# A change to a kernel

A Trainium2 kernel in Tile. Each change is traced through the code before it is run; then its result is given, and at the end why.

## The inputs

From the reference program:

~~~python
D_MODEL = 1024
BATCH = 1
SEQ = 256
DEPTH = 2
N_MIXERS = 2
N_HEADS = 16
HEAD_DIM = D_MODEL // N_HEADS
MOBA_BLOCK = 256
MOBA_TOPK = 3
Q_CHUNK = 64
CONV_WIDTH = 31
D_FF = 2816
N_SUB = 3
N_ATTN = (DEPTH + 1) // 2
N_CONV = DEPTH // 2
EPS = 1e-6
kernel_name = "moba_conformer_conv_hybrid_adaln"
_drawn_inputs = setup_inputs
def setup_inputs(seed: int = 0) -> dict:
    key = jax.random.key(seed)
    ks = jax.random.split(key, 24)
    D = D_MODEL
    nrm = lambda k, shape, fan_in: jax.random.normal(k, shape, jnp.float32) * (fan_in ** -0.5)
    small = lambda k, shape, s: jax.random.normal(k, shape, jnp.float32) * s
    return {
        "x": jax.random.normal(ks[0], (BATCH, SEQ, D), jnp.float32),
        "c": jax.random.normal(ks[1], (BATCH, D), jnp.float32),
        "norm_g": 1.0 + small(ks[2], (DEPTH, N_SUB, D), 0.02),
        "ada_w": nrm(ks[3], (DEPTH, D, N_SUB * 3 * D), D),
        "ada_b": small(ks[4], (DEPTH, N_SUB * 3 * D), 0.02),
        "ffn_w_in": nrm(ks[5], (DEPTH, 2, D, 2 * D_FF), D),
        "ffn_w_out": nrm(ks[6], (DEPTH, 2, D_FF, D), D_FF),
        "attn_w_qkv": nrm(ks[7], (N_ATTN, D, 3 * N_HEADS * HEAD_DIM), D),
        "attn_g_q": 1.0 + small(ks[8], (N_ATTN, HEAD_DIM), 0.02),
        "attn_g_k": 1.0 + small(ks[9], (N_ATTN, HEAD_DIM), 0.02),
        "attn_w_o": nrm(ks[10], (N_ATTN, N_HEADS * HEAD_DIM, D), N_HEADS * HEAD_DIM),
        "conv_w_pw1": nrm(ks[11], (N_CONV, D, 2 * D), D),
        "conv_b_pw1": small(ks[12], (N_CONV, 2 * D), 0.02),
        "conv_w_dw": nrm(ks[13], (N_CONV, CONV_WIDTH, D), CONV_WIDTH),
        "conv_b_dw": small(ks[14], (N_CONV, D), 0.02),
        "conv_ln_g": 1.0 + small(ks[15], (N_CONV, D), 0.02),
        "conv_ln_b": small(ks[16], (N_CONV, D), 0.02),
        "conv_w_pw2": nrm(ks[17], (N_CONV, D, D), D),
        "conv_b_pw2": small(ks[18], (N_CONV, D), 0.02),
    }
def setup_inputs(seed=0):
    import zlib
    import numpy as np
    out = dict(_drawn_inputs(seed))
    spreads = {}
    factors = {'norm_g': 3.196,
     'attn_g_q': 8.0,
     'attn_g_k': 8.0,
     'conv_b_pw1': 8.0,
     'conv_b_dw': 6.927,
     'conv_ln_g': 8.0,
     'conv_ln_b': 8.0,
     'conv_b_pw2': 5.934}
    for name, (base, spread) in spreads.items():
        noise = np.random.default_rng([zlib.crc32(name.encode()), seed]).standard_normal(out[name].shape)
        drawn = base * np.exp(spread * noise) if base else spread * noise
        out[name] = __import__('jax').numpy.asarray(drawn.astype(out[name].dtype))
    for name, factor in factors.items():
        out[name] = (out[name] * factor).astype(out[name].dtype)
    return out
~~~

## The kernel

This version passes the check below. Parts that the changes do not touch are left out, as marked.

~~~python
from contextlib import ExitStack
import concourse.bass as bass
import concourse.tile as tile
from concourse import mybir
from concourse.masks import make_identity
from concourse._compat import with_exitstack
F32 = mybir.dt.float32
F32R = mybir.dt.float32r
AF = mybir.ActivationFunctionType
ALU = mybir.AluOpType
AX = mybir.AxisListType
P = 128
D = 1024
T = 256
KT = D // P
DFF = 2816
NC = DFF // 256
H = 16
CW = 31
EPS = 1e-6
RAW = 6
RING = 6
PUMP = (1.75, 1.8, 1.65, 1.6, 1.6, 1.75)
AHEAD = (1, 2, 1, 1, 1, 1)
PUMP_LOOP = 5
IDLE_START = 20
IDLE_SUMS = 4
IDLE_FIRST = 12
MASKED = 1e30
class Unit:
    def __init__(self, parts, uses=2):
        self.parts, self.uses = parts, uses
        self.hi = self.lo = None
        self.ready = 0
class Vec:
    def __init__(self, layer, sub, kind):
        self.layer, self.sub, self.kind = layer, sub, kind
        self.base = (sub * 3 + kind) * D
        self.acc = self.out = None
        self.phase = 0
class Trunk:
    def __init__(self, ctx, tc, a):
        self.tc, self.nc, self.a = tc, tc.nc, a
        def pool(name, bufs=1, **kw):
            return ctx.enter_context(tc.tile_pool(name=name, bufs=bufs, **kw))
        self.const = pool("const")
        self.rawp = pool("rawp", RAW)
        self.hlp = pool("hlp", RING)
        self.keep = pool("keep")
        self.two = pool("two", 2)
        self.ps = pool("ps", 1, space=bass.MemoryType.PSUM)
        self.vecs = {(l, s, k): Vec(l, s, k) for l in range(2) for s in range(3) for k in range(3)}
# ... lines 53 to 57 left out
    def plan(self):
        a, V = self.a, self.vecs
        stream = []
        def pair_unit(w, c0, n, u):
            nk = 1024 // n
            width = DFF if w.shape[1] == 2 * DFF else D
            rows = w[u * nk * P : (u + 1) * nk * P, :].rearrange("(k p) n -> p k n", p=P)
            view = lambda s: (lambda x: x.rearrange("p (k s n) -> p k s n", s=2, n=n)[:, :, s, :])
            return Unit([([rows[:, :, c : c + n]], view(s)) for s, c in enumerate((c0, c0 + width))])
        def early_unit(w, c0, u):
            rows = w[u * 512 : (u + 1) * 512, :].rearrange("(k p) n -> p k n", p=P)
            return Unit([
                ([rows[:, 2 * s : 2 * s + 2, c : c + 256] for c in (c0, c0 + DFF)], half(s)) for s in range(2)
            ])
        def half(s):
            return lambda x: x[:, s * 1024 : s * 1024 + 1024]
        def col_unit(w, c0, u):
            rows = w[u * 512 : (u + 1) * 512, c0 : c0 + 512].rearrange("(k p) n -> p k n", p=P)
            return Unit([([rows[:, 2 * s : 2 * s + 2, :]], half(s)) for s in range(2)])
        def row_unit(w, j):
            rows = w[j * 256 : (j + 1) * 256, :].rearrange("(k p) n -> p k n", p=P)
            return Unit([([rows[:, s : s + 1, :]], half(s)) for s in range(2)])
        def put(u):
            for s in range(2):
                stream.append(("w", u, s))
        def ada(phase, *keys):
            for key in keys:
                V[key].phase = phase
            return [e for key in keys for half in range(2) for e in ada_half(key, half)]
        def ada_half(key, half):
            return [("a", V[key], 2 * q, 2, half * 512, 512) for q in range(4)]
        def weave(main, entries, start):
            done = 0
            for i, u in enumerate(main):
                put(u)
                if i >= start:
                    want = -(-len(entries) * (i + 1 - start) // (len(main) - 2 - start))
                    stream.extend(entries[done:want])
                    done = want
        def ffn(l, f):
            win, wout = a["ffn_w_in"][l, f], a["ffn_w_out"][l, f]
            return {
                "up": [[pair_unit(win, c * 256, 256, u) for u in range(2)] for c in range(NC)],
                "down": [row_unit(wout, c) for c in range(NC)],
            }
        def ffn_order(p, c0):
            o = []
            for c in range(c0, NC):
                o += p["up"][c] + ([p["down"][c - 1]] if c else [])
            return o + [p["down"][NC - 1]]
        p0 = ffn(0, 0)
# ... lines 109 to 128 left out
        w1, w2 = a["conv_w_pw1"][0], a["conv_w_pw2"][0]
        pw1 = [pair_unit(w1, b * P, P, 0) for b in range(KT)]
        for u in pw1[4:]:
            u.uses = 1
# ... lines 133 to 138 left out
        self.stream = stream
        self.units = [e[1] for e in stream if e[0] == "w" and e[2] == 0]
        self.raws = []
        self.taken = self.split = self.high = 0
    def issue(self):
        if len(self.raws) == len(self.stream):
            return
        e = self.stream[len(self.raws)]
        raw = self.rawp.tile([P, 1024], F32, name="raw", tag="raw")
        if e[0] == "w":
            srcs = e[1].parts[e[2]][0]
        else:
            _, vec, k0, nk, c0, n = e
            w = self.a["ada_w"][vec.layer].rearrange("(p k) n -> p k n", k=KT)
            srcs = [w[:, k0 : k0 + nk, vec.base + c0 : vec.base + c0 + n]]
        m = len(srcs)
        for i, src in enumerate(srcs):
            dst = raw.rearrange("p (k s n) -> p k s n", s=m, n=src.shape[2])[:, :, i, :]
            self.nc.sync.dma_start(dst, src)
        self.raws.append(raw)
    def step(self, eng=None):
        nc = self.nc
        if self.taken == len(self.stream):
            return False
        e, raw = self.stream[self.taken], self.raws[self.taken]
        if e[0] == "w":
            if self.high <= self.taken and not self.high_part(self.taken):
                return False
            u, s = e[1], e[2]
            hi, lo = (u.parts[s][1](x) for x in (u.hi, u.lo))
            raw = self.like(raw, hi)
            (eng or nc.vector).tensor_tensor(lo, raw, hi.bitcast(F32), op=ALU.subtract)
            u.ready += 1
        else:
            if e[1].phase != self.phase:
                return False
            self.ada_fold(raw, *e[1:])
        self.taken += 1
        self.issue()
        self.high = max(self.high, self.taken)
        while self.high < min(self.taken + AHEAD[self.phase], len(self.raws)) and self.high_part(self.high):
            pass
        return True
    def high_part(self, i):
        e = self.stream[i]
        if e[0] == "w":
            u, s = e[1], e[2]
            if s == 0:
                if self.split >= RING and self.units[self.split - RING].uses:
                    return False
                u.hi = self.hlp.tile([P, 2048], F32R, name="whi", tag="whi")
                u.lo = self.hlp.tile([P, 2048], F32R, name="wlo", tag="wlo")
                self.split += 1
            hi = u.parts[s][1](u.hi)
            self.nc.scalar.activation(hi, self.like(self.raws[i], hi), AF.Copy)
        self.high = i + 1
        return True
    @staticmethod
    def like(raw, view):
        return raw if len(view.shape) == 2 else raw.rearrange("p (k n) -> p k n", k=view.shape[1])
    def need(self, unit, part=1):
        while unit.ready <= part:
            if not self.step():
                raise RuntimeError("the ring is too small for this order")
    def block(self):
        self.run_sums()
        self.credit += self.quota
        while self.credit >= 1:
            self.credit -= 1
            if not self.step():
                self.credit = 0
    def take(self, n=None):
        self.quota = PUMP[self.phase] if n is None else n
    def ada_fold(self, raw, vec, k0, nk, c0, n):
        nc = self.nc
        raw = raw.rearrange("p (k n) -> p k n", n=n)
        if k0 == 0:
            if sum(job[1] == self.column_sum for job in self.sums) > 1:
                self.run_sums(True)
            vec.acc = self.fp.tile([P, n], F32, name="acc", tag="acc", bufs=2)
        dst = vec.acc
        for i in range(nk):
            k = k0 + i
            if k == 0:
                nc.vector.tensor_scalar(dst, raw[:, i, :], self.sc[:, k : k + 1], None, op0=ALU.mult)
            else:
                nc.vector.scalar_tensor_tensor(
                    dst, raw[:, i, :], self.sc[:, k : k + 1], dst, op0=ALU.mult, op1=ALU.add
                )
        if vec.kind == 2 and k0 == 4 and c0 == 0:
            vec.out = self.two.tile([P, D], F32, name="gate", tag="gate")
            nc.sync.dma_start(
                vec.out, self.a["ada_b"][vec.layer : vec.layer + 1, vec.base : vec.base + D].to_broadcast([P, D])
            )
        if k0 + nk == KT:
            if vec.kind < 2:
                self.sums.append([3, self.column_sum, vec, dst, c0])
                return
            while any(job[1] == self.row_sum for job in self.sums):
                self.run_sums(True)
            ah = self.fp.tile([P, 512], F32R, name="ah", tag="ah", bufs=1)
            al = self.fp.tile([P, 512], F32R, name="al", tag="al", bufs=1)
            nc.vector.tensor_copy(ah, dst)
            nc.vector.tensor_tensor(al, dst, ah.bitcast(F32), op=ALU.subtract)
            self.sums.append([3, self.row_sum, vec, ah, al, c0])
    def run_sums(self, force=False):
        for job in self.sums:
            job[0] -= 1
        while self.sums and (force or self.sums[0][0] < 0):
            _, f, *args = self.sums.pop(0)
            f(*args)
    def row_sum(self, vec, ah, al, c):
        nc = self.nc
        ps = self.bank("m")
        nc.tensor.matmul(ps, self.ones, ah, start=True, stop=False)
        nc.tensor.matmul(ps, self.ones, al, start=False, stop=True)
        g = vec.out[:, c : c + 512]
        nc.vector.tensor_tensor(g, ps, g, op=ALU.add)
    def column_sum(self, vec, acc, c):
        nc = self.nc
        ps = self.bank("m")
        for i in range(4):
            nc.tensor.matmul(ps[:, i : i + 1], acc[:, i * P : i * P + P], self.one, start=True, stop=True)
        self.finish(vec, ps[:, 0:4], c)
    def finish(self, vec, src, c, n=4):
        nc = self.nc
        if vec.out is None:
            vec.out = self.const.tile([P, KT], F32, name=f"mod{vec.layer}{vec.sub}{vec.kind}")
        k0 = c // P
        o = vec.out[:, k0 : k0 + n]
        r = (vec.sub * 3 + vec.kind) * KT + k0
        nc.vector.tensor_tensor(o, src, self.abT[vec.layer][:, r : r + n], op=ALU.add)
        if vec.kind == 1:
            g = (vec.layer * 3 + vec.sub) * KT + k0
            nc.vector.scalar_tensor_tensor(o, o, 1.0, self.cols[:, g : g + n], op0=ALU.add, op1=ALU.mult)
    def start(self):
        nc, a, const = self.nc, self.a, self.const
        self.mhalf = const.tile([P, KT], F32, name="mhalf")
        nc.vector.memset(self.mhalf, -0.5)
        self.one = const.tile([P, 1], F32, name="one")
        nc.vector.memset(self.one, 1.0)
        warm = const.tile([P, KT], F32, name="warm")
        nc.scalar.activation(warm, self.mhalf, AF.Silu)
        self.sc = const.tile([P, KT], F32, name="sc")
        nc.sync.dma_start(self.sc, a["c"][0].rearrange("(p k) -> p k", k=KT))
        self.x = [self.keep.tile([P, D], F32, name=f"x{t}") for t in range(2)]
        self.hh = self.keep.tile([P, KT, T], F32R, name="hh")
        self.hl = self.keep.tile([P, KT, T], F32R, name="hl")
        rows = [self.fp.tile([n, P], F32, name="rows", tag="sg", bufs=2) for n in (48, 42)]
        ab = [self.fp.tile([72, P], F32, name="ab", tag="g", bufs=3) for l in range(2)]
        nc.scalar.dma_start(rows[0], a["norm_g"].rearrange("l s (k n) -> (l s k) n", n=P))
        nc.scalar.dma_start(ab[0], a["ada_b"][0].rearrange("(k n) -> k n", n=P))
        for i in range(RAW):
            if i == 2:
                nc.sync.dma_start(self.x[0], a["x"][0, 0:P, :])
            if i == 3:
                nc.sync.dma_start(self.x[1], a["x"][0, P:T, :])
            self.issue()
        self.ident = const.tile([P, P], F32, name="ident")
        make_identity(nc, self.ident)
        self.ones = const.tile([P, P], F32R, name="ones")
        nc.vector.memset(self.ones.bitcast(F32), 1.0)
        nc.gpsimd.dma_start(ab[1], a["ada_b"][1].rearrange("(k n) -> k n", n=P))
        r = 0
        self.col = {}
        for name, ap in (
            ("b1", a["conv_b_pw1"].rearrange("o (k n) -> (o k) n", n=P)),
            ("bdw", a["conv_b_dw"].rearrange("o (k n) -> (o k) n", n=P)),
            ("lng", a["conv_ln_g"].rearrange("o (k n) -> (o k) n", n=P)),
            ("lnb", a["conv_ln_b"].rearrange("o (k n) -> (o k) n", n=P)),
            ("gq", a["attn_g_q"]), ("gq", a["attn_g_q"]), ("gk", a["attn_g_k"]), ("gk", a["attn_g_k"]),
        ):
            n, w = ap.shape
            if w == P:
                nc.gpsimd.dma_start(rows[1][r : r + n, :], ap)
                self.col[name] = 48 + r
                r += n
            elif name not in self.col:
                nc.gpsimd.dma_start(rows[1][r : r + 1, 0:64], ap)
                self.col[name] = 48 + r
            else:
                nc.gpsimd.dma_start(rows[1][r : r + 1, 64:P], ap)
                r += 1
        nc.scalar.activation(self.sc, self.sc, AF.Silu)
        self.cols = const.tile([P, 96], F32, name="cols")
        self.abT = [const.tile([P, 72], F32, name=f"abT{l}") for l in range(2)]
        junk = self.bank("y")
        def idle(n):
            for _ in range(n):
                nc.tensor.matmul(junk, self.ones, self.ones.unsqueeze(1).to_broadcast([P, 4, P]), start=True, stop=True)
        idle(IDLE_START)
        pt = self.bank("y")
        nc.tensor.transpose(pt[:, 0:48], rows[0], self.ident[:48, :48])
        nc.tensor.transpose(pt[:, P : P + 72], ab[0], self.ident[:72, :72])
        self.ss[0] = self.two.tile([P, 2], F32, name="ss0", tag="ss0")
        self.ss[1] = self.two.tile([P, 2], F32, name="ss1", tag="ss1")
        up = self.p[0]["up"]
        def constants():
            pt = self.bank("m")
            nc.tensor.transpose(pt[:, 0:42], rows[1], self.ident[:42, :42])
            nc.tensor.transpose(pt[:, P : P + 72], ab[1], self.ident[:72, :72])
            nc.scalar.activation(self.cols[:, 48:90], pt[:, 0:42], AF.Copy)
            nc.scalar.activation(self.abT[1], pt[:, P : P + 72], AF.Copy)
            gq, gk = self.col["gq"], self.col["gk"]
            nc.vector.tensor_scalar(
                self.gqk, self.gqk, self.cols[:, gq : gq + 1], self.cols[:, gk : gk + 1], op0=ALU.mult, op1=ALU.mult
            )
        def need(c, q):
            self.need(up[c][q // 2], q % 2)
        def turn(q, fold):
            fin = self.early_sum(q, *fold, idle)
            ps = self.early_transposes(q)
            if not q:
                idle(IDLE_FIRST)
            if q:
                need(0, q)
                fin()
            else:
                fin()
                need(0, q)
            put = self.early_turn(q, ps)
            need(min(q, 1), q)
            put()
            need(1, q)
        fold = self.early_fold(0)
        nc.vector.tensor_copy(self.cols[:, 0:48], pt[:, 0:48])
        nc.vector.tensor_copy(self.abT[0], pt[:, P : P + 72])
        for t in range(2):
            self.square(t, 0), self.square(t, 1)
        for t in range(2):
            self.rms(t, (0,))
        turn(0, fold)
        def lead(U):
            for q in range(4):
                for c in range(2):
                    U(0, c, q), U(1, c, q)
                    if q == 3:
                        self.block()
                need(2, q)
                if q < 3:
                    fold = self.early_fold(q + 1)
                    if q == 1:
                        self.scaled(0, 1), self.scaled(1, 1)
                    turn(q + 1, fold)
                U(0, 2, q), U(1, 2, q)
            constants()
        return lead
    def early_fold(self, q):
        nc = self.nc
        accs = []
        for e in range(3):
            raw = self.raws[self.taken].rearrange("p (k n) -> p k n", k=4)
            if e != 1:
                acc = self.fp.tile([P, 512], F32, name="acc", tag="acc", bufs=2)[:, 0:256]
                accs.append(acc)
            for i in range(4):
                k = 4 * (e % 2) + i
                if k == 0:
                    nc.vector.tensor_scalar(acc, raw[:, i, :], self.sc[:, k : k + 1], None, op0=ALU.mult)
                else:
                    nc.vector.scalar_tensor_tensor(
                        acc, raw[:, i, :], self.sc[:, k : k + 1], acc, op0=ALU.mult, op1=ALU.add
                    )
            self.taken += 1
            self.issue()
        last = self.raws[self.taken].rearrange("p (k n) -> p k n", k=4)
        self.taken += 1
        self.high = max(self.high, self.taken)
        return accs, last
    def early_sum(self, q, accs, last, idle):
        nc = self.nc
        ps = self.bank("m")
        for j, acc in enumerate(accs):
            if j and not q:
                idle(IDLE_SUMS)
            for i in range(2):
                cs, o = slice(i * P, i * P + P), ps[:, 2 * j + i : 2 * j + i + 1]
                for k in range(4 * j):
                    nc.tensor.matmul(o, last[:, k, cs], self.sc[:, 4 + k : 5 + k], start=k == 0, stop=False)
                nc.tensor.matmul(o, acc[:, cs], self.one, start=j == 0, stop=True)
        self.issue()
        def fin():
            for j, kind in enumerate((1, 0)):
                self.finish(self.vecs[0, 0, kind], ps[:, 2 * j : 2 * j + 2], q * 256, 2)
        return fin
    def early_transposes(self, q):
        ps = self.bank("m")
        for i in range(2):
            for t in range(2):
                c = (q % 2) * 256 + i * P
                o = (2 * i + t) * P
                self.nc.tensor.transpose(ps[:, o : o + P], self.zs[t, q // 2][:, c : c + P], self.ident)
        return ps
    def early_turn(self, q, ps):
        nc = self.nc
        S, B = self.vecs[0, 0, 1].out, self.vecs[0, 0, 0].out
        hf = self.two.tile([P, 4, P], F32, name="hf", tag="hf")
        h = hf.rearrange("p (i t) n -> p i (t n)", i=2)
        hi, lo = (x[:, 2 * q : 2 * q + 2, :] for x in (self.hh, self.hl))
        for i in range(2):
            k = 2 * q + i
            nc.scalar.activation(
                h[:, i, :], ps[:, i * T : i * T + T], AF.Identity, scale=S[:, k : k + 1], bias=B[:, k : k + 1]
            )
        nc.scalar.activation(hi, h, AF.Copy)
        return lambda: nc.vector.tensor_tensor(lo, h, hi.bitcast(F32), op=ALU.subtract)
    def residual(self, t, y, gate, f, last=False):
        nc, x = self.nc, self.x[t]
        if not last:
            self.ss[t] = self.two.tile([P, 2], F32, name=f"ss{t}", tag=f"ss{t}")
        for o, n in ((0, 512), (512, 256), (768, 256)) if last else ((0, 512), (512, 512)):
            s, h = slice(o, o + n), o // 512
            tmp = self.two.tile([P, 512], F32, name="tmp", tag="tmp", bufs=1)[:, 0:n]
            nc.vector.scalar_tensor_tensor(
                tmp, y[h][:, o % 512 : o % 512 + n], f, gate[:, s], op0=ALU.mult, op1=ALU.mult
            )
            nc.vector.tensor_tensor(x[:, s], x[:, s], tmp, op=ALU.add)
            if last:
                nc.sync.dma_start(self.a["out"][0, t * P : (t + 1) * P, s], x[:, s])
            else:
                self.square(t, h)
        if not last:
            self.rms(t)
    def square(self, t, h):
        sq = self.two.tile([P, 512], F32, name="sq", tag="sq", bufs=1)
        self.nc.scalar.activation(
            sq, self.x[t][:, h * 512 : h * 512 + 512], AF.Square, accum_out=self.ss[t][:, h : h + 1]
        )
    def rms(self, t, halves=(0, 1)):
        nc, ss = self.nc, self.ss[t]
        v = self.two.tile([P, 1], F32, name=f"v{t}", tag=f"v{t}")
        r = self.rs[t] = self.two.tile([P, 1], F32, name=f"r{t}", tag=f"r{t}")
        nc.vector.scalar_tensor_tensor(v, ss[:, 0:1], EPS * D, ss[:, 1:2], op0=ALU.add, op1=ALU.add)
        nc.gpsimd.tensor_tensor(r, v, self.mhalf[:, 0:1], op=ALU.pow)
        for h in halves:
            self.scaled(t, h)
    def scaled(self, t, h):
        z = self.zs[t, h] = self.two.tile([P, 512], F32, name="z", tag="z", bufs=3)
        self.nc.vector.tensor_scalar(
            z, self.x[t][:, h * 512 : h * 512 + 512], self.rs[t], float(D) ** 0.5, op0=ALU.mult, op1=ALU.mult
        )
    def turn(self, t, l, s):
        hf = [self.modulate(t, l, s, h) for h in range(2)]
        for h in range(2):
            self.put_h(t, h, hf[h])
    def modulate(self, t, l, s, h):
        nc = self.nc
        S, B = self.vecs[l, s, 1].out, self.vecs[l, s, 0].out
        z = self.zs[t, h]
        ps = self.bank("m")
        for i in range(4):
            nc.tensor.transpose(ps[:, i * P : i * P + P], z[:, i * P : i * P + P], self.ident)
        hf = self.two.tile([P, 4, P], F32, name="hf", tag="hf")
        for i in range(4):
            k = 4 * h + i
            src = ps[:, i * P : i * P + P]
            if h == 0:
                nc.vector.tensor_scalar(hf[:, i, :], src, S[:, k : k + 1], B[:, k : k + 1], op0=ALU.mult, op1=ALU.add)
            else:
                nc.scalar.activation(hf[:, i, :], src, AF.Identity, scale=S[:, k : k + 1], bias=B[:, k : k + 1])
        return hf
    def put_h(self, t, h, hf):
        nc = self.nc
        hi = self.hh[:, 4 * h : 4 * h + 4, t * P : t * P + P]
        lo = self.hl[:, 4 * h : 4 * h + 4, t * P : t * P + P]
        nc.scalar.activation(hi, hf, AF.Copy)
        nc.vector.tensor_tensor(lo, hf, hi.bitcast(F32), op=ALU.subtract)
    def mm3(self, out, lh, ll, rh, rl, start, stop):
        nc = self.nc
        nc.tensor.matmul(out, lh, rh, start=start, stop=False)
        nc.tensor.matmul(out, lh, rl, start=False, stop=False)
        nc.tensor.matmul(out, ll, rh, start=False, stop=stop)
    def cols512(self, ps, t, unit, u):
        self.need(unit)
        self.block()
        ts = slice(t * P, t * P + P)
        for k in range(4):
            kk = 4 * u + k
            cs = slice(k * 512, k * 512 + 512)
            self.mm3(ps, self.hh[:, kk, ts], self.hl[:, kk, ts], unit.hi[:, cs], unit.lo[:, cs], kk == 0, kk == 7)
        unit.uses -= 1
    def rows256(self, y, lh, ll, unit, first, last, mid=None):
        self.need(unit)
        self.block()
        for h in range(2):
            if h and mid:
                mid()
            for k in range(2):
                cs = slice(k * D + h * 512, k * D + h * 512 + 512)
                self.mm3(y[h], lh(k), ll(k), unit.hi[:, cs], unit.lo[:, cs], first and k == 0, last and k == 1)
        unit.uses -= 1
    def bank(self, tag):
        return self.ps.tile([P, 512], F32, name=tag, tag=tag, bufs={"u": 2, "m": 2, "y": 4}[tag])
    def new_y(self):
        return [self.bank("y") for _ in range(2)]
    def ffn(self, i, l, s, before, after, first=None, last=False, mid=None):
        nc, p = self.nc, self.p[i]
# ... lines 536 to 538 left out
        def gate(t, c):
            ps = us.pop((t, c))
            if c not in gs:
                gs[c] = self.fp.tile([P, 2, 256], F32, name="g", tag="g", bufs=3)
            sg = self.fp.tile([P, 256], F32, name="sg", tag="sg", bufs=2)
            nc.scalar.activation(sg, ps[:, 0:256], AF.Silu)
            nc.vector.tensor_tensor(gs[c][:, t, :], ps[:, 256:512], sg, op=ALU.mult)
        def U(t, c, u):
            if u == 0:
                us[t, c] = self.bank("u")
            self.cols512(us[t, c], t, up[c][u], u)
            if u == 1:
                gate(t, c)
        def Uq(t, c, q):
            if q == 0:
                us[t, c] = self.bank("y" if c else "u")
            unit, ts = up[c][q // 2], slice(t * P, t * P + P)
            for k in (2 * q, 2 * q + 1):
                cs = slice(k % 4 * 512, k % 4 * 512 + 512)
                self.mm3(
                    us[t, c], self.hh[:, k, ts], self.hl[:, k, ts], unit.hi[:, cs], unit.lo[:, cs], k == 0, k == 7
                )
            if q % 2:
# ... lines 562 to 564 left out
        def TR(c, ts=(0, 1)):
            ps = self.bank("m")
            g = gs[c]
            for j, t in enumerate(ts):
                for k in range(2):
                    o = (2 * j + k) * P
                    nc.tensor.transpose(ps[:, o : o + P], g[:, t, k * P : k * P + P], self.ident)
            if c not in gts:
                gts[c] = [
                    self.fp.tile([P, 2, 256], F32R, name=n, tag=n, bufs=3) for n in ("gh", "gl")
# ... lines 575 to 577 left out
            src = ps[:, 0 : n * 256].rearrange("p (t n) -> p t n", t=n)
            nc.scalar.activation(hi, src, AF.Copy)
            nc.vector.tensor_tensor(lo, src, hi.bitcast(F32), op=ALU.subtract)
        def Dn(t, c, mid=None):
            if t not in y:
                y[t] = self.new_y()
            hi, lo = gts[c]
            self.rows256(
                y[t], lambda k: hi[:, t, k * P : k * P + P], lambda k: lo[:, t, k * P : k * P + P],
                down[c], c == 0, c == NC - 1, mid,
            )
        if first:
# ... lines 590 to 598 left out
            U(0, 5, 1), U(1, 5, 1), Dn(0, 4), Dn(1, 4)
        else:
            take = self.take
            take(0), U(0, 0, 0), take(1), U(0, 0, 1)
# ... lines 603 to 608 left out
        e = NC - 1
        for c in range(6 if first else 2, e):
            U(0, c, 0), U(1, c, 0), TR(c - 1)
            if c == 7 and mid:
                mid()
            U(0, c, 1), U(1, c, 1)
# ... lines 615 to 617 left out
        self.need(down[e])
        self.run_sums(True)
        Dn(0, e)
        g2 = self.vecs[l, s, 2].out
        self.residual(0, y[0], g2, 0.5, last)
        take(0), U(1, e, 1), take(1), Dn(1, e - 1, lambda: TR(e, (1,)))
        after()
        Dn(1, e)
        self.residual(1, y[1], g2, 0.5, last)
    def attention_constants(self):
        nc = self.nc
        self.gqk = self.const.tile([P, KT], F32, name="gqk")
        for h in range(H):
            r = 64 * (h % 2)
            nc.gpsimd.memset(self.gqk[r : r + 64, h // 2 : h // 2 + 1], -0.125 * 2.0 ** (8.0 * (h + 1) / H))
        self.dist = self.const.tile([P, T], F32, name="dist")
        nc.gpsimd.iota(
            self.dist, pattern=[[-1, T]], base=P, channel_multiplier=1, allow_small_or_imprecise_dtypes=True
        )
        nc.gpsimd.affine_select(
            out=self.dist, in_=self.dist, pattern=[[-1, T]], compare_op=ALU.is_ge, fill=MASKED,
            base=P, channel_multiplier=1,
        )
    def attention(self, ap, before, after):
        nc = self.nc
        us, post, qn, qT, vt, pr, pT, osb, y = {}, {}, {}, {}, {}, {}, {}, {}, {}
        def U(t, units, u):
            if u == 0:
                us[t, id(units)] = self.bank("y")
            self.cols512(us[t, id(units)], t, units[u], u)
        def qk_post(t, g):
            ps = us.pop((t, id(self.qk[g])))
            sq = self.two.tile([P, 512], F32, name="sq", tag="sq", bufs=1)
            nc.scalar.activation(sq, ps, AF.Square)
            s8 = ap.tile([P, 8], F32, name="s8", tag="s8", bufs=2)
            r8 = ap.tile([P, 8], F32, name="r8", tag="r8", bufs=2)
            nc.vector.tensor_reduce(s8, sq.rearrange("p (h d) -> p h d", d=64), axis=AX.X, op=ALU.add)
            nc.vector.tensor_scalar(s8, s8, 1.0 / 64, EPS, op0=ALU.mult, op1=ALU.add)
            nc.gpsimd.tensor_tensor(r8, s8, self.mhalf, op=ALU.pow)
            post[t, g] = ps, r8
        def qk_norm(t, g):
            ps, r8 = post.pop((t, g))
            q = self.two.tile([P, 512], F32, name="z", tag="z", bufs=3)
            nc.vector.tensor_tensor(
                q.rearrange("p (h d) -> p h d", d=64), ps.rearrange("p (h d) -> p h d", d=64),
                r8.unsqueeze(2).to_broadcast([P, 8, 64]), op=ALU.mult,
            )
            qn[t, g] = q
        def qk_turn(t, g):
            q = qn.pop((t, g))
            if g not in qT:
                qT[g] = [ap.tile([P, 2, T], F32, name=n, tag=n, bufs=2) for n in ("qT", "kT")]
            ps = self.bank("m")
            for i in range(4):
                nc.tensor.transpose(ps[:, i * P : i * P + P], q[:, i * P : i * P + P], self.ident)
            pv = ps.rearrange("p (i n) -> p i n", n=P)
            ts = slice(t * P, t * P + P)
            for i in range(2):
                nc.scalar.activation(
                    qT[g][0][:, i, ts], pv[:, i, :], AF.Copy, scale=self.gqk[:, 2 * g + i : 2 * g + i + 1]
                )
            nc.scalar.activation(qT[g][1][:, :, ts], pv[:, 2:4, :], AF.Copy)
        def v_post(t, j):
            if j not in vt:
                vt[j] = ap.tile([P, 2, 512], F32, name="vt", tag="vt", bufs=2)
            nc.scalar.activation(vt[j][:, t, :], us.pop((t, id(self.v[j]))), AF.Copy)
        ranges = ((0, P), (P, 3 * P))
        def scores(pair):
            q, k = qT[pair // 2]
            i = pair % 2
            heads = (2 * pair, 2 * pair + 1)
            ps = {h: self.bank("u") for h in heads}
            for t, (c0, c1) in enumerate(ranges):
                for h in heads:
                    r = 64 * (h % 2)
                    nc.tensor.matmul(
                        ps[h][:, c0:c1], q[r : r + 64, i, t * P : t * P + P], k[r : r + 64, i, 0 : c1 - c0],
                        start=True, stop=True,
                    )
            for h in heads:
                p = ap.tile([P, 3 * P], F32, name="p", tag="p", bufs=3)
                st = ap.tile([P, 4], F32, name="st", tag="st", bufs=4)
                for t, (c0, c1) in enumerate(ranges):
                    nc.vector.tensor_tensor_reduce(
                        out=p[:, c0:c1], in0=ps[h][:, c0:c1], in1=self.dist[:, T - (c1 - c0) :],
                        scale=2.0 ** (-8.0 * (h + 1) / H), scalar=3e38,
                        op0=ALU.add, op1=ALU.min, accum_out=st[:, t : t + 1],
                    )
                for t, (c0, c1) in enumerate(ranges):
                    nc.scalar.activation(
                        p[:, c0:c1], p[:, c0:c1], AF.Exp, bias=st[:, t : t + 1], scale=-1.0,
                        accum_out=st[:, 2 + t : 3 + t],
                    )
                pr[h] = p, st
        def p_norm(pair):
            for h in (2 * pair, 2 * pair + 1):
                p, st = pr[h]
                nc.vector.reciprocal(st[:, 2:4], st[:, 2:4])
                for t, (c0, c1) in enumerate(ranges):
                    nc.vector.tensor_scalar(p[:, c0:c1], p[:, c0:c1], st[:, 2 + t : 3 + t], None, op0=ALU.mult)
        def p_turn(pair):
            for h in (2 * pair, 2 * pair + 1):
                p, _ = pr.pop(h)
                ps = self.bank("m")
                for i in range(3):
                    nc.tensor.transpose(ps[:, i * P : i * P + P], p[:, i * P : i * P + P], self.ident)
                pT[h] = ap.tile([P, 3 * P], F32, name="pT", tag="pT", bufs=4)
                nc.scalar.activation(pT[h], ps[:, 0 : 3 * P], AF.Copy)
        def values(pair):
            ps = self.bank("m")
            heads = (2 * pair, 2 * pair + 1)
            for t, (c0, c1) in enumerate(((0, T), (T, 3 * P))):
                for h in heads:
                    r, c = 64 * (h % 2), (h % 8) * 64
                    nc.tensor.matmul(
                        ps[r : r + 64, t * P : T], vt[h // 8][:, t, c : c + 64], pT[h][:, c0:c1],
                        start=t == 0, stop=t == 1,
# ... lines 735 to 737 left out
            if pair < 4:
                osb[pair] = ap.tile([P, T], F32, name="osb", tag="osb", bufs=4)
                nc.scalar.activation(osb[pair], ps[:, 0:T], AF.Copy)
            else:
                put_o(pair, ps[:, 0:T])
        def put_o(pair, src):
            nc.scalar.activation(self.hh[:, pair, :], src, AF.Copy)
            nc.vector.tensor_tensor(self.hl[:, pair, :], src, self.hh[:, pair, :].bitcast(F32), op=ALU.subtract)
        def O(t, j):
            if t not in y:
                y[t] = self.new_y()
            st = lambda x: (lambda k: x[:, 2 * j + k, t * P : t * P + P])
            self.rows256(y[t], st(self.hh), st(self.hl), self.o[j], j == 0, j == 3)
        S, X, V, Q = scores, p_turn, values, qk_turn
        A, B, C, E = self.qk
        v0, v1 = self.v
        take = self.take
        N, M = qk_norm, p_norm
        R, W, Z = qk_post, v_post, put_o
# ... lines 757 to 774 left out
        self.need(self.o[3])
        self.run_sums(True)
        O(0, 3)
        gate = self.vecs[0, 1, 2].out
# ... lines 779 to 781 left out
    def taps(self):
        nc = self.nc
        wdw = self.a["conv_w_dw"][0]
        self.w2 = self.const.tile([P, 8, 32], F32, name="w2")
        tq = [self.fp.tile([P, P], F32, name=f"tq{i}") for i in range(2)]
        for i in range(2):
            nc.gpsimd.memset(tq[i], 0.0)
            for q in range(4):
                r = 16 * i + 4 * q
                n = min(4, CW - r)
                nc.gpsimd.dma_start(
                    tq[i][32 * q : 32 * q + 32, 0 : n * 32].rearrange("b (j c) -> b j c", c=32),
                    wdw[r : r + n, :].rearrange("j (b c) -> b j c", c=32),
                )
        def fin():
            ps = self.bank("m")
            for i in range(2):
                nc.tensor.transpose(ps[:, i * P : i * P + P], tq[i], self.ident)
            nc.scalar.activation(self.w2.rearrange("p q b -> p (q b)"), ps[:, 0 : 2 * P], AF.Copy)
        return fin
    def conv(self, cp, before, after):
        nc, a = self.nc, self.a
# ... lines 804 to 806 left out
        mask = cp.tile([P, 32], F32, name="mask")
        nc.gpsimd.tensor_tensor(mask, self.ident[:, 0:32], self.ident[:, 32:64], op=ALU.add)
        for i in range(2, 4):
            nc.gpsimd.tensor_tensor(mask, mask, self.ident[:, 32 * i : 32 * i + 32], op=ALU.add)
        ub = [cp.tile([P, 288], F32, name=f"ub{i}") for i in range(3)]
        for u in ub:
            nc.gpsimd.memset(u[:, 0:30], 0.0)
            nc.gpsimd.memset(u[:, 286:288], 0.0)
        us, R, wd, cs, yv, st, mv, rs = {}, {}, {}, {}, {}, {}, {}, {}
        def wide(b):
            wd[b] = cp.tile([P, 8, 4, 32], F32, name="wd", tag="wd", bufs=2)
            nc.gpsimd.tensor_tensor(
                wd[b], self.w2[:, :, 4 * b : 4 * b + 4].unsqueeze(3).to_broadcast([P, 8, 4, 32]),
                mask.unsqueeze(1).unsqueeze(1).to_broadcast([P, 8, 4, 32]), op=ALU.mult,
            )
        def U(b):
            unit = self.pw1[b]
            self.need(unit)
            self.block()
            us[b] = self.bank("u")
            for s in range(2):
                out = us[b][:, s * T : s * T + T]
                for k in range(KT):
                    cs = slice(k * 256 + s * P, k * 256 + s * P + P)
                    self.mm3(out, unit.hi[:, cs], unit.lo[:, cs], self.hh[:, k, :], self.hl[:, k, :], k == 0, k == KT - 1)
            unit.uses -= 1
        def UT(ps, b, t):
            unit = self.pw1[b]
            self.need(unit)
            self.block()
            ts = slice(t * P, t * P + P)
            for k in range(KT):
                cs = slice(k * 256, k * 256 + 256)
                self.mm3(ps, self.hh[:, k, ts], self.hl[:, k, ts], unit.hi[:, cs], unit.lo[:, cs], k == 0, k == KT - 1)
            unit.uses -= 1
        def evac(ps):
            e = self.two.tile([P, 512], F32, name="z", tag="z", bufs=3)
            nc.scalar.activation(e, ps, AF.Copy)
            return e
        def across(b, t, e, c):
            if b not in us:
                us[b] = self.bank("u")
            for s in range(2):
                nc.tensor.transpose(
                    us[b][:, s * T + t * P : s * T + t * P + P], e[:, c + s * P : c + s * P + P], self.ident
                )
        def glu(b):
            ps = us.pop(b)
            u = ub[b % 3]
            sg = cp.tile([P, T], F32, name="sg", tag="sg", bufs=2)
            nc.scalar.activation(sg, ps[:, T:], AF.Sigmoid, bias=cols[:, b1 + 8 + b : b1 + 9 + b])
            nc.vector.scalar_tensor_tensor(
                u[:, 30:286], ps[:, 0:T], cols[:, b1 + b : b1 + b + 1], sg, op0=ALU.add, op1=ALU.mult
            )
        def spread(b):
            u = ub[b % 3]
            R[b] = cp.tile([P, 4, 284], F32, name="R", tag="R", bufs=2)
            for g in range(4):
                for j in range(4):
                    dst, src = R[b][32 * j : 32 * j + 32, g, :], u[32 * g : 32 * g + 32, j : j + 284]
                    if 4 * g + j in (1, 4, 7, 10, 13):
                        nc.scalar.activation(dst, src, AF.Copy)
                    else:
                        nc.vector.tensor_copy(dst, src)
        def C(b, t0=0, n=T):
            if b not in cs:
                cs[b] = self.bank("m")
                us["v", b] = cp.tile([P, T], F32, name="v", tag="v", bufs=2)
# ... lines 875 to 884 left out
        def VT(b, ts=(0, 1)):
            v = us["v", b]
            h, i = b // 4, b % 4
            for t in ts:
                if i == 0:
                    yv[t, h] = self.bank("y")
                nc.tensor.transpose(yv[t, h][:, i * P : i * P + P], v[:, t * P : t * P + P], self.ident)
            if i == 3:
                for t in ts:
                    if h == 0:
                        st[t] = cp.tile([P, 2, 6], F32, name=f"st{t}")
                    nc.vector.bn_stats(st[t][:, h, :], yv[t, h])
        def moments(t):
            mv[t] = cp.tile([P, 2], F32, name=f"mv{t}")
            rs[t] = cp.tile([P, 1], F32, name=f"lr{t}")
            nc.vector.bn_aggr(mv[t], st[t])
            nc.vector.tensor_scalar(rs[t], mv[t][:, 1:2], EPS, None, op0=ALU.add)
            nc.gpsimd.tensor_tensor(rs[t], rs[t], self.mhalf[:, 0:1], op=ALU.pow)
        def norm(t, h):
            z = self.two.tile([P, 512], F32, name="z", tag="z", bufs=3)
            nc.vector.tensor_scalar(z, yv[t, h], mv[t][:, 0:1], rs[t], op0=ALU.subtract, op1=ALU.mult)
            self.zs[t, h] = z
        def swish(t, h):
# ... lines 908 to 911 left out
            hf = self.two.tile([P, 4, P], F32, name="hf", tag="hf")
# ... lines 913 to 919 left out
        def put(t, h):
            hf = self.zs[t, h]
            for i in (0, 2):
                k = 4 * h + i
                hi = self.hh[:, k : k + 2, t * P : t * P + P]
                lo = self.hl[:, k : k + 2, t * P : t * P + P]
                nc.vector.tensor_copy(hi, hf[:, i : i + 2, :])
                nc.vector.tensor_tensor(lo, hf[:, i : i + 2, :], hi.bitcast(F32), op=ALU.subtract)
        y = {}
        def O(t, j):
            if t not in y:
                y[t] = self.new_y()
            st_ = lambda x: (lambda k: x[:, 2 * j + k, t * P : t * P + P])
            self.rows256(y[t], st_(self.hh), st_(self.hl), self.pw2[j], j == 0, j == 3)
        gate = self.vecs[1, 1, 2].out
        warm = cp.tile([P, KT], F32, name="warm")
        b2 = cp.tile([P, D], F32, name="b2")
# ... lines 937 to 997 left out
    def run(self):
        tc = self.tc
        def turn(t, l, s):
            return lambda: self.turn(t, l, s)
        with tc.tile_pool(name="f0", bufs=1) as self.fp:
            self.attention_constants()
            self.ffn(0, 0, 0, None, turn(0, 0, 1), self.start())
        with tc.tile_pool(name="at", bufs=1) as ap:
            self.fp, self.phase = ap, 1
            self.attention(ap, turn(1, 0, 1), turn(0, 0, 2))
        with tc.tile_pool(name="f1", bufs=1) as self.fp:
            self.ffn(1, 0, 2, turn(1, 0, 2), turn(0, 1, 0))
            self.ffn(2, 1, 0, turn(1, 1, 0), turn(0, 1, 1), mid=self.taps())
        with tc.tile_pool(name="cv", bufs=1) as cp:
            self.fp, self.phase = cp, 4
            self.conv(cp, turn(1, 1, 1), turn(0, 1, 2))
        with tc.tile_pool(name="f3", bufs=1) as self.fp:
            self.ffn(3, 1, 2, turn(1, 1, 2), lambda: None, last=True)
@with_exitstack
def trunk(ctx: ExitStack, tc: tile.TileContext, ins, out):
    a = dict(ins, out=out)
    t = Trunk(ctx, tc, a)
    ctx.enter_context(tc.manual_schedule())
    t.run()
_INS = [
# ... lines 1023 to 1026 left out
def kernel(**inputs):
# ... lines 1028 to 1032 left out
    for name in _INS:
        v = _np.ascontiguousarray(inputs[name])
        arrays[f"in_{name}_dram"] = v
        aps[name] = nc.dram_tensor(f"in_{name}_dram", v.shape, mybir.dt.from_np(v.dtype), kind="ExternalInput").ap()
    out = nc.dram_tensor("out_0_dram", (1, T, D), F32, kind="ExternalOutput").ap()
# ... lines 1038 to 1042 left out
~~~

## The check

Each version is built for the chip and then run in the instruction-level simulator with its race detector on. The run must end, and the outputs must be finite and agree with the reference within bounds. A version can fail by a data race, a semaphore race, a deadlock, NaN or inf, wrong values, a read of memory that it has not written, or a refusal by the build. The simulator fills memory that was never written with NaN and refuses most reads of bytes that still belong to an earlier tile. Tile gives a tile its slot at its first write; tiles of one tag take their slots in the order in which the code first writes them, while other ready work may be reordered; a deadlock over slots is found when the kernel is built.

## Change 1, to the kernel above

~~~diff
--- before.py
+++ after.py
@@ -289,9 +289,9 @@
         nc.scalar.dma_start(rows[0], a["norm_g"].rearrange("l s (k n) -> (l s k) n", n=P))
         nc.scalar.dma_start(ab[0], a["ada_b"][0].rearrange("(k n) -> k n", n=P))
         for i in range(RAW):
+            if i == 1:
+                nc.sync.dma_start(self.x[0], a["x"][0, 0:P, :])
             if i == 2:
-                nc.sync.dma_start(self.x[0], a["x"][0, 0:P, :])
-            if i == 3:
                 nc.sync.dma_start(self.x[1], a["x"][0, P:T, :])
             self.issue()
         self.ident = const.tile([P, P], F32, name="ident")
@@ -320,6 +320,12 @@
                 nc.gpsimd.dma_start(rows[1][r : r + 1, 64:P], ap)
                 r += 1
         nc.scalar.activation(self.sc, self.sc, AF.Silu)
+        self.sc32 = self.fp.tile([P, KT, 32], F32, name="sc32")
+        nc.gpsimd.tensor_copy(self.sc32, self.sc.unsqueeze(2).to_broadcast([P, KT, 32]))
+        self.pick = const.tile([P, 1], F32, name="pick")
+        nc.vector.tensor_reduce(
+            self.pick, self.ident.rearrange("p (k c) -> p k c", c=32)[:, :, 0], axis=AX.X, op=ALU.add
+        )
         self.cols = const.tile([P, 96], F32, name="cols")
         self.abT = [const.tile([P, 72], F32, name=f"abT{l}") for l in range(2)]
         junk = self.bank("y")
@@ -346,8 +352,7 @@
         def need(c, q):
             self.need(up[c][q // 2], q % 2)
         def turn(q, fold):
-            fin = self.early_sum(q, *fold, idle)
-            ps = self.early_transposes(q)
+            fin, ps = self.early_sum(q, *fold, idle)
             if not q:
                 idle(IDLE_FIRST)
             if q:
@@ -385,42 +390,55 @@
         return lead
     def early_fold(self, q):
         nc = self.nc
-        accs = []
-        for e in range(3):
+        acc = self.fp.tile([P, 512], F32, name="acc", tag="acc", bufs=2)[:, 0:256]
+        shift = []
+        for e in range(4):
             raw = self.raws[self.taken].rearrange("p (k n) -> p k n", k=4)
-            if e != 1:
-                acc = self.fp.tile([P, 512], F32, name="acc", tag="acc", bufs=2)[:, 0:256]
-                accs.append(acc)
+            self.taken += 1
+            self.high = max(self.high, self.taken)
+            if e >= 2:
+                shift.append(raw)
+                continue
             for i in range(4):
-                k = 4 * (e % 2) + i
+                k = 4 * e + i
                 if k == 0:
                     nc.vector.tensor_scalar(acc, raw[:, i, :], self.sc[:, k : k + 1], None, op0=ALU.mult)
                 else:
                     nc.vector.scalar_tensor_tensor(
                         acc, raw[:, i, :], self.sc[:, k : k + 1], acc, op0=ALU.mult, op1=ALU.add
                     )
-            self.taken += 1
             self.issue()
-        last = self.raws[self.taken].rearrange("p (k n) -> p k n", k=4)
-        self.taken += 1
-        self.high = max(self.high, self.taken)
-        return accs, last
-    def early_sum(self, q, accs, last, idle):
-        nc = self.nc
-        ps = self.bank("m")
-        for j, acc in enumerate(accs):
-            if j and not q:
+        return acc, shift
+    def early_sum(self, q, acc, shift, idle):
+        nc = self.nc
+        def scale(ps):
+            for i in range(2):
+                nc.tensor.matmul(ps[:, i : i + 1], acc[:, i * P : i * P + P], self.one, start=True, stop=True)
+        rows = self.bank("m" if q else "y")
+        if not q:
+            ps = self.bank("m")
+            scale(ps)
+        for e, raw in enumerate(shift):
+            if not q:
                 idle(IDLE_SUMS)
-            for i in range(2):
-                cs, o = slice(i * P, i * P + P), ps[:, 2 * j + i : 2 * j + i + 1]
-                for k in range(4 * j):
-                    nc.tensor.matmul(o, last[:, k, cs], self.sc[:, 4 + k : 5 + k], start=k == 0, stop=False)
-                nc.tensor.matmul(o, acc[:, cs], self.one, start=j == 0, stop=True)
-        self.issue()
+            for k in range(4):
+                nc.tensor.matmul(
+                    rows[32 * k : 32 * k + 32, 0:256], self.sc32[:, 4 * e + k, :], raw[:, k, :],
+                    start=e == 0, stop=e == 1,
+                )
+            self.issue()
+        br = self.two.tile([P, 256], F32, name="br", tag="sq", bufs=1)
+        nc.scalar.activation(br, rows[:, 0:256], AF.Copy)
+        pt = self.early_transposes(q)
+        if q:
+            ps = self.bank("m")
+            scale(ps)
+        for i in range(2):
+            nc.tensor.matmul(ps[:, 2 + i : 3 + i], br[:, i * P : i * P + P], self.pick, start=True, stop=True)
         def fin():
             for j, kind in enumerate((1, 0)):
                 self.finish(self.vecs[0, 0, kind], ps[:, 2 * j : 2 * j + 2], q * 256, 2)
-        return fin
+        return fin, pt
     def early_transposes(self, q):
         ps = self.bank("m")
         for i in range(2):
~~~

### Trace

1. Hunks in diff order.
 - x loads: `self.x[0]` now goes out at `i == 1` and `self.x[1]` at `i == 2` on the sync queue.
 - Constants: `sc32` [128, 8, 32] is added to pool f0, written by gpsimd. `pick` [128, 1] is added to const, written by VectorE.
 - `turn`: `fin` and the transpose bank now both come from `early_sum`.
 - `early_fold`: one `acc` instead of two. Entries 2 and 3 are passed on raw as `shift`, with no `issue()` for them.
 - `early_sum`: four 32-partition matmul groups into `rows`, a `br` copy (pool two, tag "sq"), transposes moved inside, and a sum by `pick`. Tags touched: "m", "y", "sq", "raw".

2. x loads. Both tiles are allocated before the loop, and each load is still issued once. Six `issue()` calls remain, so `raws` starts at length 6. Readers (`square`, `scaled`) come later in the code, and Tile orders them behind the DMAs.

3. Is `sc32` written from a ready `sc`? The lines run `nc.scalar.activation(self.sc, self.sc, AF.Silu)`, then `nc.gpsimd.tensor_copy(self.sc32, self.sc.unsqueeze(2).to_broadcast([P, KT, 32]))`. The copy is SBUF to SBUF, legal on GpSimd, and 8×32 elements fill the whole tile. Its input was written by ScalarE, so the dependency crosses engines and Tile adds the wait. The neighbouring gpsimd work is DMA issue into `rows[1]`, which is disjoint.

4. What does `pick` hold? `self.ident.rearrange("p (k c) -> p k c", c=32)[:, :, 0]` selects columns 0, 32, 64 and 96: shape [128, 4], step 32. Partition p sums to 1 when p is 0, 32, 64 or 96, else 0. The reduce runs along the free axis, fp32 in and out, which VectorE can do. `make_identity` is earlier in the code, so `ident` is written.

5. Does the arithmetic match? Previously entries 0 and 1 folded kind 1, k 0..7. Entry 2 folded k 0..3 of kind 0, and `last` used `self.sc[:, 4 + k : 5 + k]`, which is k 4..7. Now e=0 of `shift` uses `sc32[:, 0..3]` and e=1 uses `sc32[:, 4..7]`, the same pairing.
 Row 32k+m of `rows` gets sum over p of sc[p, k]·raw2[p, k, n] + sc[p, 4+k]·raw3[p, k, n], equal for all m. The last matmul gives out[m] = sum over p of br[p, i·128+m]·pick[p], which takes one row from each of the four groups. That is the full sum over 8 k. Columns 2 and 3 of `ps` are kind 0, as `fin` reads with `2 * j` at j=1.

6. Are the matmul shapes legal? Stationary is [128, 32] fp32, moving [128, 256] fp32, output [32, 256] at partitions 0, 32, 64 and 96. The Trainium skill lets column tiles start at those four positions, and 256 fp32 is half a bank. `br` × `pick` is [128, 128] by [128, 1], the shape `column_sum` already uses with `self.one`.

7. Do the four groups in one bank destroy each other's written-bits? For e=0 the starts run at k=0..3, then e=1 accumulates. By the Trainium skill's PSUM page a start clears the 2 KiB bank only on the quadrants the output touches. Start k=3 touches partitions 96..127 only, so quadrant 0 keeps its bits and e=1 adds. Between e=0 and e=1 at q=0, `idle(IDLE_SUMS)` starts in `junk`, another live tile and so another bank. In `ps`, columns 0 and 1 are finished before the starts on columns 2 and 3; these clear bits, not data, and nothing accumulates there later. All 128 partitions of columns 0:256 are written before `br` reads them.

8. Tag "m" has two slots; is there a wait cycle? At q=0: `ps` takes one, the transposes take the other, `rows` sits in "y". At q=1: `rows` takes slot A, transposes B, `ps` needs A again. The last reader of `rows` is `nc.scalar.activation(br, rows[:, 0:256], AF.Copy)`, before `scale(ps)` in the code. That activation depends only on the matmuls ahead of it and on the "sq" slot. ScalarE work ahead of it concerns earlier turns and weight splits already issued. So A frees. The previous turn's `ps` and transposes were read by `fin` and `early_turn` before. q=3 repeats q=1.

9. Tag "y" has four slots. Order of first writes: `junk` 1, `pt` 2, `rows` 3, us[0,1] 4, us[1,1] 5. The fifth needs one of the first three. `junk` is last written at `idle(IDLE_FIRST)` in turn 0; `pt` is read by the two `tensor_copy` lines and `rows` by `br`, all before `lead` runs. The later `new_y` pairs then find the other early banks and the us banks, the latter freed by `gate`. Lines 590 to 598 are left out. A total of five early tiles, all with earlier last accesses, adds no hold that outlives turn 0.

10. Tag "sq", one slot. At q=0 the four `square` writes precede `br`; nobody reads their output. `br` of q is read by the two `pick` matmuls before `br` of q+1 is written and before any `residual` square. The [128, 256] tile fits, as a tag is sized to its largest tile.

11. The raw ring. At q=0: taken goes 0 to 4 in `early_fold` with two issues (entries 6, 7 into slots of entries 0, 1), then `early_sum` issues after each `shift` raw is read: entries 8, 9 over slots of 2, 3. Could anything step in between with too few raws? Between `early_fold(0)` and `turn(0, fold)` are copies, squares and `rms`; between `early_fold(q + 1)` and its turn only `self.scaled`. None call `step`. Each q ends at four taken, four issued, so length is taken+6 again. `self.high` is raised with each taken. The new DMA into slot 2 waits on TensorE readers instead of VectorE; the loads that those matmuls wait for are issued earlier, so these waits alone put the sync queue in no cycle.

12. `early_transposes` moved behind `br`: `zs[t, q // 2]` for q=2 comes from `self.scaled(0, 1), self.scaled(1, 1)` before turn 2. Still written first. The removed second `acc` leaves the two-slot tag with less pressure, and `scale` reads `acc` in the same turn.

13. Space. f0: acc 4096, ah and al 4096, g 6144, sg 2048, gh and gl 12288, sc32 1024 = 29696 bytes. Shared: const about 4608 with pick, rawp 24576, hlp 98304, keep 24576, two 22912 = 174976. Together 204672, against about 208 KiB. Pool at comes to 35584, so 210560, of which only 32 are new. That is within the approximate 208 KiB, and the base passes. Left-out lines keep the total from being confirmed. Growth there is one 32-byte tile.

14. No fault was found. The riskiest new access is the four-quadrant accumulation in `rows` with its slot reuse by `ps`; the quadrant-wise clear and the `br` copy before `scale(ps)` close it. A small residue remains for the 32 bytes in const. The forecast is a pass.

Verdict before the run: it passes the check (chance of passing: 89 in 100).

### Result

The version passed the check.

## Why change 1 passed

A near version deadlocked:

~~~text
DeadlockException: Deadlock detected!
Tile m_225 (needed by I-233, InstMatmult from kernel.py::427) is waiting for a slot of tag 'm' (without tag= or offset=, a tile's tag is its name) of pool 'ps' (bufs=2); all of that tag's slots are held by m_220, m_226.
Tile raw_237 (needed by I-238, InstDMACopy from kernel.py::157) is waiting for a slot of tag 'raw' (without tag= or offset=, a tile's tag is its name) of pool 'rawp' (bufs=6); all of that tag's slots are held by raw_124, raw_126, raw_128, raw_131, raw_189, raw_196.
If the tiles on a line above must be live at the same time, raise bufs= for their tag or give some of them another tag.
[cut]
~~~

From that version to this one:

~~~diff
--- before.py
+++ after.py
@@ -353,9 +353,5 @@
             self.need(up[c][q // 2], q % 2)
         def turn(q, fold):
-            if not q:
-                ps = self.early_transposes(q)
-            fin = self.early_sum(q, *fold, idle)
-            if q:
-                ps = self.early_transposes(q)
+            fin, ps = self.early_sum(q, *fold, idle)
             if not q:
                 idle(IDLE_FIRST)
@@ -416,9 +412,11 @@
     def early_sum(self, q, acc, shift, idle):
         nc = self.nc
-        rows = self.bank("m")
-        ps = self.bank("m")
-        for i in range(2):
-            if not q:
+        def scale(ps):
+            for i in range(2):
                 nc.tensor.matmul(ps[:, i : i + 1], acc[:, i * P : i * P + P], self.one, start=True, stop=True)
+        rows = self.bank("m" if q else "y")
+        if not q:
+            ps = self.bank("m")
+            scale(ps)
         for e, raw in enumerate(shift):
             if not q:
@@ -432,7 +430,8 @@
         br = self.two.tile([P, 256], F32, name="br", tag="sq", bufs=1)
         nc.scalar.activation(br, rows[:, 0:256], AF.Copy)
-        for i in range(2):
-            if q:
-                nc.tensor.matmul(ps[:, i : i + 1], acc[:, i * P : i * P + P], self.one, start=True, stop=True)
+        pt = self.early_transposes(q)
+        if q:
+            ps = self.bank("m")
+            scale(ps)
         for i in range(2):
             nc.tensor.matmul(ps[:, 2 + i : 3 + i], br[:, i * P : i * P + P], self.pick, start=True, stop=True)
@@ -440,5 +439,5 @@
             for j, kind in enumerate((1, 0)):
                 self.finish(self.vecs[0, 0, kind], ps[:, 2 * j : 2 * j + 2], q * 256, 2)
-        return fin
+        return fin, pt
     def early_transposes(self, q):
         ps = self.bank("m")
~~~

The easiest place to break is turn 0, where the row sums, `ps` and the transposes are all alive and tag "m" has `bufs={"u": 2, "m": 2, "y": 4}[tag]`, so two slots. One line that keeps it right is `rows = self.bank("m" if q else "y")`: at q=0 only `ps` and the transposes use "m".

The near version took all three from "m" at q=0: transposes first, then `ps`, whose `acc` matmuls come before the row matmuls, then `rows`. Its message fits: m_225, needed by a matmul, waits while m_220 and m_226 hold both slots. The message does not say what the tiles are, but its numbers, read as one count over tiles and instructions, match the code: four transposes fit between m_220 and m_225, `rows` and `ps` are made one after the other as m_225 and m_226, and two `acc` and four idle matmuls come before I-233, the first row matmul. So m_220 is the transposes, m_226 `ps` and m_225 `rows`.

The circle follows from the code. The transposes are read by `early_turn`, which needs `S` and `B` from `fin`. `fin` needs `ps` finished by the `pick` matmuls. Those read `br`, which reads `rows`. The raw_237 line is likely a consequence: a load cannot reuse a slot whose reader, a row matmul, is stuck.

For q≥1 `rows` does use "m", but `nc.scalar.activation(br, rows[:, 0:256], AF.Copy)` comes before `ps` is first written in `scale(ps)`, so the slot is returned. The two-slot limit is from the code; the first-write slot rule is from the check's text. The near version gave no program.

On a chip. No chip run of this version is shown, and a pass in the simulator leaves that open.

The trace in hindsight. Step 8 decided it: at q=0 "`rows` sits in "y"", and for later turns the `br` copy frees the slot before `scale(ps)`.

Step 9 is false in its count "A total of five early tiles". `Uq` takes `self.bank("y" if c else "u")`, and `lead` calls c=1 and c=2 for both t, so four such tiles follow `junk`, `pt` and `rows`: seven. The fifth, sixth and seventh each reuse a slot of the first three, all of which have their last access by the end of turn 0. That `lead` receives `Uq` rests on left-out lines, though its q up to 3 fits only that function.

The result settles the doubt of step 13: the version builds within its space.

To carry over. When a change adds a PSUM tile to a tag with two slots, list for the first turn and for later turns separately which tiles of that tag are alive together, and follow each one's last reader back to see whether it needs the tile still waiting.
